# A change to a kernel

A Trainium2 kernel in raw Bass. Each change is traced through the code before it is run; then its result is given, and at the end why.

## The inputs

From the reference program:

~~~python
D_MODEL = 2048
BATCH = 1
SEQ = 256
DEPTH = 1
MIX_WIDTH = D_MODEL
ATTN_WIDTH = MIX_WIDTH // 2
CONV_WIDTH = MIX_WIDTH - ATTN_WIDTH
N_HEADS = 8
HEAD_DIM = ATTN_WIDTH // N_HEADS
QK_DIM = HEAD_DIM // 2
CONV_K = 3
D_FF = ((8 * D_MODEL + 3 * 256 - 1) // (3 * 256)) * 256
N_BUCKETS = 32
MAX_DISTANCE = 128
Q_BLOCK = 128
NORM_EPS = 1e-6
SUBLN_EPS = 1e-5
IN_COLS = 3 * ATTN_WIDTH + 3 * CONV_WIDTH
N_META = 16
HEAD_DIM_2 = 64
RWKV_HEADS = 16
RWKV_WIDTH = RWKV_HEADS * HEAD_DIM_2
FOX_HEADS = 16
FOX_WIDTH = FOX_HEADS * HEAD_DIM_2
DECAY_LORA = 96
AAA_LORA = 96
GATE_LORA = 256
D_FF_2 = -(-8 * D_MODEL // (3 * 256)) * 256
RMS_EPS = 1e-6
GN_EPS = 64e-5
ATTN_SCALE = HEAD_DIM_2 ** -0.5
RWKV_SPLITS = (RWKV_WIDTH, 2 * RWKV_WIDTH, 3 * RWKV_WIDTH,
               3 * RWKV_WIDTH + DECAY_LORA, 3 * RWKV_WIDTH + DECAY_LORA + AAA_LORA)
RWKV_COLS = 3 * RWKV_WIDTH + DECAY_LORA + AAA_LORA + GATE_LORA
FOX_SPLITS = (FOX_WIDTH, 2 * FOX_WIDTH, 3 * FOX_WIDTH)
def setup_inputs(seed=0):
    out = dict(first_inputs(seed))
    for name, value in second_inputs(seed + 1).items():
        if name != "x":
            out[name + "_2"] = value
    return out
def setup_inputs(seed=0):
    import zlib
    import numpy as np
    out = dict(_drawn_inputs(seed))
    spreads = {}
    factors = {'lambda_q1': 3.548,
     'lambda_q2': 56.63,
     'norm1_g_2': 2.999,
     'rwkv_w2_2': 8.0,
     'rwkv_a0_2': 7.363,
     'rwkv_k_k_2': 64.0,
     'rwkv_k_a_2': 5.288,
     'rwkv_gn_w_2': 30.381,
     'rwkv_gn_b_2': 64.0,
     'fox_q_norm_g_2': 8.0,
     'fox_k_norm_g_2': 8.0,
     'norm2_g_2': 8.0}
    for name, (base, spread) in spreads.items():
        noise = np.random.default_rng([zlib.crc32(name.encode()), seed]).standard_normal(out[name].shape)
        drawn = base * np.exp(spread * noise) if base else spread * noise
        out[name] = __import__('jax').numpy.asarray(drawn.astype(out[name].dtype))
    for name, factor in factors.items():
        out[name] = (out[name] * factor).astype(out[name].dtype)
    return out
~~~

## The kernel

This version passes the check below. Parts that the changes do not touch are left out, as marked.

~~~python
import math
from contextlib import ExitStack
import numpy as np
import concourse.bass as bass
from concourse import mybir
P = 128
D = 2048
SEQ = 256
META = 16
TOK = META + SEQ
KT = D // P
FF = 5632
FT = FF // P
HEADS = 8
HD = 128
QK = 64
# ... lines 17 to 19 left out
CT = 1024 // P
LANES = 16
RHD = 64
LORA = 96
RWKV_COLS = 3 * 1024 + 2 * LORA + 256
FOX0 = RWKV_COLS
# ... lines 26 to 31 stand in the diff
MASKED = -1e30
DECAY_SCALE = -math.exp(-0.5)
RMS_EPS = 1e-6
SUBLN_EPS = 1e-5
# ... lines 36 to 40 left out
AX = mybir.AxisListType.X
def constants():
# ... lines 43 to 54 left out
    def sums(n):
# ... lines 56 to 90 left out
class Order:
    def __init__(self, sem, steps):
        self.sem, self.steps, self.next = sem, {s: n + 1 for n, s in enumerate(steps)}, 0
        assert len(self.steps) == len(steps)
    def did(self, step):
        self.next += 1
        assert self.steps[step] == self.next, (step, self.steps[step], self.next)
        return self.sem, 1
    def after(self, step):
        return self.sem, self.steps[step]
class Linear:
# ... lines 102 to 107 stand in the diff
        self.t1 = first_tile + iters * tiles_per_iter
def transformer_pair_kernel(nc, a, out, table_at):
    ctx = ExitStack()
    with ctx:
        sb = lambda name, shape, dt=F32: ctx.enter_context(nc.sbuf_tensor(name, shape, dt))
        sem = lambda name: ctx.enter_context(nc.semaphore(name))
        w_raw = sb("w_raw", [P, RAW, UNIT_K, UNIT_C])
        w_hi = sb("w_hi", [P, 2, UNIT_K, UNIT_C], F32R)
        w_lo = sb("w_lo", [P, 2, UNIT_K, UNIT_C], F32R)
        act_hi = sb("act_hi", [P, KT, TOK], F32R)
        act_lo = sb("act_lo", [P, KT, TOK], F32R)
# ... lines 119 to 121 left out
        T = {n: tab[:, b:e] for n, (b, e) in table_at.items() if e <= n_tab}
        vec = sb("vec", [P, 2, P])
        rstd = sb("rstd", [P, TOK])
        inv = sb("inv", [P, TOK])
        ones = sb("ones", [P, P])
        lam = sb("lam", [P, 8])
        lam_in = sb("lam_in", [P, 4, QK])
        small = sb("small", [P, 64])
        small2 = sb("small2", [RHD, 2, TOK])
# ... lines 131 to 133 left out
        psum = ctx.enter_context(nc.psum_tensor("psum", [P, 8, 512], F32))
# ... lines 135 to 142 left out
        line_dram = nc.dram_tensor("bias_lines", [HEADS, P, SEQ + P], F32, kind="Internal").ap()
        ident = T["ident"]
        G_PRE, G_POST, G_FPRE, G_FPOST, G_CONV, W_CONV, G_SUBLN = 0, 16, 32, 48, 64, 72, 96
        (G_N1, G_N2, V_A0, V_KK, V_KA, V_RK, V_GNW, V_GNB, MU_RKV, MU_W, MU_A, MU_G, G_FQ,
         G_FK) = 0, 16, 32, 40, 48, 56, 64, 72, 80, 104, 105, 106, 108, 109
        def va(col):
            return vec[:, 0, col:col + 1]
        def vb(col):
            return vec[:, 1, col:col + 1]
        X = slice(META, TOK)
        def cols(w, kt0, col, step, width=UNIT_C):
            v = w.rearrange("(k p) n -> p k n", p=P)
            def src(i):
# ... lines 156 to 161 stand in the diff
                return v[:, bass.ds(i, 1), :, col:col + UNIT_C].rearrange("p i k n -> p (i k) n")
            return src
        w_in, w_out, w_down = a["w_in"][0], a["w_out"][0], a["w_down"][0]
        w_in2, w_o2 = a["w_in_2"][0], a["w_o_2"][0]
# ... lines 166 to 174 stand in the diff
            ("down", 11, [rows(w_down, c * UNIT_C) for c in range(4)], 0),
            ("rkv", 6, [cols(w_in2, k, 0, UNIT_C) for k in full], 4),
            ("lora", 1, [cols(w_in2, k, 3072, 0, 448) for k in full], 4),
            ("fox", 6, [cols(w_in2, k, FOX0, UNIT_C) for k in full], 4),
            ("gates", 8, [cols(w_in2, k, GATE0, UNIT_C) for k in full], 4),
            ("branch", 4, [cols(w, k, 0, UNIT_C) for w in (w_a2, w_b2) for k in (0, 4)], 8),
            ("w_o", 4, [cols(w_o2, k, 0, UNIT_C) for k in full], 4),
# ... lines 182 to 194 stand in the diff
        extra_ready = [sem(f"extra_ready{n}") for n in range(RAW)]
        hi_ready = sem("hi_ready")
        lo_ready = sem("lo_ready")
        unit_used = sem("unit_used")
        acc_done = sem("acc_done")
        acc_free = sem("acc_free")
        act_hi_ready = sem("act_hi_ready")
        act_lo_ready = sem("act_lo_ready")
# ... lines 203 to 249 left out
        def unit_mm(lin, i, s, tiles, k0, tok, start, stop, first_of_bank=None):
# ... lines 251 to 253 left out
            for m, (dst, c, wd, place) in enumerate(tiles):
                if start and place is not None and place >= 0:
                    wait(pe, acc_free, lin.t0 + lin.tiles * i + place - 3)
                for k in range(UNIT_K):
                    w1, w0 = w_hi[:, s % 2, k, c:c + wd], w_lo[:, s % 2, k, c:c + wd]
                    x1, x0 = act_hi[:, k0 + k, tok], act_lo[:, k0 + k, tok]
# ... lines 260 to 262 left out
                    mm = pe.matmul(dst, w0, x1, start=False, stop=stop and k == UNIT_K - 1,
                                   skip_group_check=True)
                if m == len(tiles) - 1:
                    mm.then_inc(unit_used, 1)
                elif stop and place != -1:
                    mm.then_inc(acc_done, 1)
        def wait_tile(lin, i, g, m):
            if m == 3:
# ... lines 271 to 277 stand in the diff
                    f()
        def stream_act(lin, hooks={}, after_unit={}):
            def body(i):
                for s in range(len(lin.units)):
# ... lines 282 to 287 left out
        def stream_dve(lin, evac, hooks={}):
# ... lines 289 to 303 left out
        def stream_pe(lin, tok, hooks={}, widths=(P,) * 4, ks=None):
# ... lines 305 to 307 left out
            def body(i):
                for s in range(n):
                    run_hooks(hooks, i, s)
                    g, k = divmod(s, size)
                    c = np.cumsum((0,) + widths)
                    tiles = [(psum[0:widths[m], m, 0:ntok], int(c[m]), widths[m], 4 * g + m)
                             for m in range(4)]
                    if lin.extra:
                        tiles = [(psum[0:96, 4, 0:ntok], UNIT_C - 96, 96, -1)] + tiles
# ... lines 317 to 322 stand in the diff
                body(i, 1)
                body(i + 1, 0)
            body(steps - 2, 1)
            body(steps - 1, 0)
        def down_act(lin, act_base):
            def body(i, slot):
                if isinstance(i, int) and i < 2:
                    nc.scalar.wait_ge(unit_used, lin.u0)
                else:
                    nc.scalar.wait_ge(unit_used, lin.u0 + 4 * (i - 1))
                if isinstance(i, int) and i == 0:
                    nc.scalar.wait_ge(*hid_ready(lin))
                nc.scalar.activation(act_hi[:, 4 * slot:4 * slot + 4, X], hid[:, bass.ds(4 * i, 4), :],
                                     ACT.Copy).then_inc(act_hi_ready, 1)
# ... lines 337 to 370 left out
        def take_tiles(lin, i, g, dst, op1=None):
# ... lines 372 to 377 left out
            def evac(i, g):
                if g == 0:
                    take_tiles(lin, i, 0, lambda m: gate_n[:, m])
                else:
                    take_tiles(lin, i, 1, lambda m: up_n[:, m])
                    nc.vector.wait_ge(silu_done, n + i + 1)
                    nc.vector.wait_ge(acc_free, lin.t0 + 8 * i + 8)
                    nc.vector.tensor_tensor(hid[:, bass.ds(4 * i, 4), :], gate_s, up_n, ALU.mult) \
                        .then_inc(hid_done, 1)
# ... lines 387 to 417 left out
        def norm_inv(name, tok, bank=4):
            n = tok.stop - tok.start
            def f():
                nc.vector.wait_ge(mean_done, NORM[name] + 1)
                nc.vector.tensor_scalar(inv[:, tok], psum[:, bank, 0:n], 1.0 / D, RMS_EPS,
                                        ALU.mult, ALU.add).then_inc(var_done, 1)
                nc.vector.wait_ge(var_done, NORM[name] + 1)
                nc.vector.reciprocal(inv[:, tok], inv[:, tok]).then_inc(inv_done, 1)
            return f
        def norm_rstd(name, tok):
            def f():
                nc.scalar.wait_ge(inv_done, NORM[name] + 1)
                nc.scalar.activation(rstd[:, tok], inv[:, tok], ACT.Sqrt).then_inc(rstd_done, 1)
            return f
        ACT_BASE, at = {}, 0
        for n in ("w_in", "w_out", "ffn", "down", "rkv", "branch", "w_o", "ffn2", "down2"):
            ACT_BASE[n] = at
# ... lines 435 to 440 stand in the diff
            nc.scalar.activation(act_hi[:, k, tok], src, ACT.Copy,
                                 scale=1.0 if gain is None else gain).then_inc(act_hi_ready, 1)
        def part_lo(name, src, k, tok, gain=None):
            nc.vector.wait_ge(act_hi_ready, ACT_BASE[name] + k + 1)
            hi = act_hi[:, k, tok].bitcast(F32)
# ... lines 446 to 452 left out
        def parts_wait(name, units=4, per=4):
# ... lines 454 to 517 left out
        lines_out, bias_loaded = sem("lines_out"), [sem("bias_loaded0"), sem("bias_loaded1")]
# ... lines 519 to 629 left out
        def start_sp_lines():
            nc.sync.wait_ge(*start_dve.after(("line", HEADS - 1)))
            nc.sync.dma_start(line_dram[:, :, 0:SEQ + P - 1].rearrange("h p n -> p h n"), lines) \
                .then_inc(lines_out, 16)
        proj = area(0, 6 * CT, SEQ)
        q_t, k_t, v_t, gb_t, gc_t, hc_t = (proj[:, CT * n:CT * (n + 1)] for n in range(6))
        v_tok = area(12288, 2, 1024)
        bias = area(14336, 2, SEQ)
        s_buf = area(14848, 2, 768)
        e_buf = area(16384, 2, 768)
        wt_buf = area(17920, 2, 384)
        H = HEADS
        at_pe_steps = [("v", n) for n in range(4)]
        at_act_steps = [("v", n) for n in range(4)]
        at_dve_steps = []
        for i in range(H + 1):
            at_pe_steps += [("scores", i)] * (i < H)
            at_pe_steps += [("wt", i - 1), ("o", i - 1)] * (i > 0)
# ... lines 648 to 685 stand in the diff
                            r = slice(c * QK, (c + 1) * QK)
                            n = P * (b + 1)
                            mm = pe.matmul(psum[:, 2 * (i % 2) + c, P * b:P * b + n],
# ... lines 689 to 734 stand in the diff
                    if i >= 2:
                        s.wait_ge(*at_dve.after(("w", i - 2)))
                    for r in range(4):
                        b, c = divmod(r, 2)
                        n = P * (b + 1)
                        col = slice(2 * P * b + c * n, 2 * P * b + (c + 1) * n)
                        mm = s.activation(e_buf[:, i % 2, col], s_buf[:, i % 2, col], ACT.Exp,
# ... lines 742 to 868 stand in the diff
                for s, src in enumerate(lin.units):
                    u = lin.u0 + n * i + s
                    w = src(i)
                    wait(nc.sync, lo_ready, 2 * (u - RAW + 1))
                    nc.sync.dma_start(w_raw[:, s % RAW, :, :], w).then_inc(raw_ready[s % RAW], 16)
# ... lines 874 to 877 left out
        def down_sp(lin):
            def body(i):
                for s, src in enumerate(lin.units):
                    w = src(i)
                    nc.sync.wait_ge(lo_ready, 2 * (lin.u0 + 4 * i + s - RAW + 1))
                    nc.sync.dma_start(w_raw[:, s % RAW, :, :], w).then_inc(raw_ready[s % RAW], 16)
            with nc.sync.Fori(0, lin.iters) as i:
                body(i)
        def down_copy(lin):
            for m in range(KT):
                s, last = m // 4, m | 1
# ... lines 889 to 895 stand in the diff
        BLOCK2_IN = ("rkv", lambda k: vb(G_N1 + k), ALL)
        def take(lin, i, g, dst, tok, widths=(P,) * 4):
            n = tok.stop - tok.start
            for m in range(4):
                wait_tile(lin, i, g, m)
                w = widths[m]
                nc.vector.tensor_tensor(dst(m)[0:w], psum[0:w, m, 0:n], rstd[0:w, tok], ALU.mult) \
                    .then_inc(acc_free, 1)
# ... lines 904 to 1246 left out
                v.tensor_scalar(kf, a_t, 1.0, vb(V_KA + j), ALU.subtract, ALU.mult).then_inc(*D_("t1"))
# ... lines 1248 to 1489 left out
                v.tensor_scalar(fmx, fmx, -1.0, None, ALU.mult).then_inc(*D_("neg"))
# ... lines 1491 to 1609 left out
        def branch_evac(i, g):
# ... lines 1611 to 1613 left out
            for m in range(4):
                wait_tile(lin, i, g, m)
                dst = merged[:, bass.ds(4 * i + m, 1), :] if g == 0 else gated[:, m:m + 1]
                v.tensor_tensor(dst, psum[:, m:m + 1, 0:SEQ], gates[:, bass.ds(KT * g + 4 * i + m, 1), :],
                                ALU.mult).then_inc(acc_free, 1)
            if g == 1:
                v.wait_ge(acc_free, lin.t0 + 8 * i + 8)
                part = merged[:, bass.ds(4 * i, 4), :]
                v.tensor_tensor(part, part, gated, ALU.add).then_inc(merged_done, 1)
        def add_evac(i, g):
            lin, v = L["w_o"], nc.vector
            for m in range(4):
                wait_tile(lin, i, g, m)
                t = res[:, bass.ds(4 * i + m, 1), X]
                v.tensor_tensor(t, psum[:, m:m + 1, 0:SEQ], t, ALU.add).then_inc(acc_free, 1)
        def down2_add():
            lin = L["down2"]
            for m in range(KT):
                s, last = m // 4, m | 1
# ... lines 1633 to 1639 stand in the diff
            return acc_free, L["down2"].t1
        y_out = area(0, 2, D)
        end_pe, end_cp, stored = sem("end_pe"), [sem("end_act"), sem("end_dve")], sem("stored")
        def end_pe_work():
            for n in range(8):
                b, g = divmod(n, 4)
# ... lines 1646 to 1651 left out
        def end_copy(which):
            for n in range(which, 8, 2):
                b, g = divmod(n, 4)
                dst = y_out[:, b, g * 512:(g + 1) * 512]
                if which:
                    nc.vector.wait_ge(end_pe, n + 1)
                    nc.vector.tensor_copy(dst, psum[:, n, :]).then_inc(end_cp[1], 1)
                else:
                    nc.scalar.wait_ge(end_pe, n + 1)
                    nc.scalar.activation(dst, psum[:, n, :], ACT.Copy).then_inc(end_cp[0], 1)
# ... lines 1662 to 1667 left out
        block = ctx.enter_context(nc.Block())
        @block.sync
        def _(sp):
# ... lines 1671 to 1677 stand in the diff
            stream_sp(L["rkv"])
            stream_sp(L["lora"])
            rwkv_sp()
            stream_sp(L["fox"])
# ... lines 1682 to 1686 left out
            end_sp()
        @block.tensor
        def _(pe):
# ... lines 1690 to 1696 stand in the diff
            down_pe(L["down"], ACT_BASE["down"])
            post_pe(1)
            stream_pe(L["rkv"], ALL, both(parts_wait("rkv"), {3: [norm_mean("n1", ALL)]}))
# ... lines 1700 to 1710 left out
        def _(act):
            start_act_work()
            act.wait_ge(*start_dve.after("vec"))
            for k in range(KT):
                if k % 2 == 0:
                    act.wait_ge(*start_dve.after(("x", k)))
# ... lines 1717 to 1723 stand in the diff
                       ffn_silu(L["ffn"], 0))
            down_act(L["down"], ACT_BASE["down"])
            post_act(1, "fpost", L["down"].t1 - KT, *BLOCK2_IN)
# ... lines 1727 to 1732 left out
            act.wait_ge(acc_free, L["gates"].t1)
# ... lines 1734 to 1750 left out
        def _(v):
            start_dve_work()
            for k in range(KT):
                part_lo("w_in", res[:, k, X], k, X, va(G_PRE + k))
            lin = L["w_in"]
            def to_proj(i, g):
                if isinstance(i, int) and i == 0:
                    v.wait_ge(rstd_done, NORM["pre"] + 1)
                    v.wait_ge(lines_out, 16)
# ... lines 1760 to 1766 stand in the diff
            evac = ffn_evac(L["ffn"], 0)
            def ffn_take(i, g):
                if isinstance(i, int) and i == 0 and g == 0:
                    v.wait_ge(rstd_done, NORM["fpre"] + 1)
                evac(i, g)
# ... lines 1772 to 1775 left out
            def to_z(first, widths=(P,) * 4):
                def evac(i, g):
                    if first == 0 and isinstance(i, int) and i == 0:
                        v.wait_ge(rstd_done, NORM["n1"] + 1)
                    take(L["lora" if first else "rkv"], i, g,
                         lambda m: z[:, bass.ds(first + 4 * i + m, 1), 1:ZP], ALL, widths)
# ... lines 1782 to 1836 left out
~~~

## The check

Each version is built for the chip and then run in the instruction-level simulator with its race detector on. The run must end, and the outputs must be finite and agree with the reference within bounds. A version can fail by a data race, a semaphore race, a deadlock, NaN or inf, wrong values, a read of memory that it has not written, or a refusal by the build. The simulator fills memory that was never written with NaN and refuses most reads of bytes that still belong to an earlier tile. The race detector takes semaphore waits and drains, with what follows from them, as order. Queue order serves between TensorE's matmuls and transposes, except in the row-tile case below; on another engine it does not order a compute instruction's write after an earlier compute instruction's read, whatever the distance. It also counts as data races, when nothing orders them, two engines on one PSUM bank and 32-partition quadrant, reads included; two matmuls from different row tiles of one tiling mode into one bank and quadrant; and two Pool instructions in which different Q7 cores both read or both write the same 16 partitions, the cores being counted from each operand's start partition. A wait on an engine's compute instruction covers its earlier compute instructions. Most reads of SBUF or PSUM bytes last written under another tensor's name are refused, padding included.

## Change 1, to the kernel above

~~~diff
--- before.py
+++ after.py
@@ -26,6 +26,9 @@
 GATE0 = RWKV_COLS + 3 * 1024 + LANES
 UNIT_K = 4
 UNIT_C = 512
+SIDE_K = 8
+SIDE_C = 256
+SIDE_BANK = 6
 RAW = 4
 LAMBDA_INIT = 0.2
 ARENA = 19400
@@ -102,6 +105,7 @@
     def __init__(self, iters, units, first_unit, first_tile, tiles_per_iter):
         self.iters, self.units = iters, units
         self.u0, self.t0, self.tiles = first_unit, first_tile, tiles_per_iter
+        self.d0, self.whole = 0, True
         self.width = units[0](0).shape[2]
         self.extra = None
         self.u1 = first_unit + iters * len(units)
@@ -156,6 +160,11 @@
                 c = bass.ds(col + step * i, width) if step else slice(col, col + width)
                 return v[:, kt0:kt0 + UNIT_K, c]
             return src
+        def halves(w, blocks):
+            v = w.rearrange("(k p) n -> p k n", p=P)
+            def src(s):
+                return lambda i: v[:, 8 * s:8 * s + 8, blocks[i]:blocks[i] + SIDE_C]
+            return [src(0), src(1)]
         def rows(w, col):
             v = w.rearrange("(i k p) n -> p i k n", p=P, k=UNIT_K)
             def src(i):
@@ -166,9 +175,11 @@
         w_a2, w_b2, w_gu2, w_down2 = (a["w_branch_a_2"][0], a["w_branch_b_2"][0],
                                       a["w_gate_up_2"][0], a["w_down_2"][0])
         full = range(0, KT, UNIT_K)
-        W_OUT_K = (8, 12, 0, 4)
+        W_OUT_K = (0, 4, 8, 12)
+        CONV_BLOCKS = [4096 + SIDE_C * n for n in range(8)] + [3072 + SIDE_C * n for n in range(4)]
         plan = [
-            ("w_in", 12, [cols(w_in, k, 0, UNIT_C) for k in full], 4),
+            ("w_in", 6, [cols(w_in, k, 0, UNIT_C) for k in full], 4),
+            ("conv", 12, halves(w_in, CONV_BLOCKS), 2),
             ("w_out", 4, [cols(w_out, k, 0, UNIT_C) for k in W_OUT_K], 4),
             ("ffn", 11, [cols(a["w_gate"][0], k, 0, UNIT_C) for k in full]
              + [cols(a["w_up"][0], k, 0, UNIT_C) for k in full], 8),
@@ -182,13 +193,15 @@
             ("ffn2", 11, [cols(w_gu2, k, c, UNIT_C) for c in (0, FF) for k in full], 8),
             ("down2", 11, [rows(w_down2, c * UNIT_C) for c in range(4)], 0),
         ]
-        L, u, t = {}, 0, 0
+        L, u, t, d = {}, 0, 0, 0
         for name, iters, units, tiles in plan:
-            L[name] = Linear(iters, units, u, t, tiles)
-            u, t = L[name].u1, L[name].t1
+            lin = L[name] = Linear(iters, units, u, t, tiles)
+            lin.d0, lin.whole = d, tiles != 2
+            u, t = lin.u1, lin.t1
             if tiles == 0:
                 t += KT
-                L[name].t1 = t
+                lin.t1 = t
+            d += (lin.t1 - lin.t0) // 4 * 3 if lin.whole else (lin.t1 - lin.t0) // 2
         L["lora"].extra = [cols(w_in2, k, GATE0 - LANES, 0, 64) for k in full]
         L["lora"].width = UNIT_C
         raw_ready = [sem(f"raw_ready{n}") for n in range(RAW)]
@@ -271,7 +284,7 @@
                 size = len(lin.units) * 4 // max(lin.tiles, 4)
                 nc.vector.wait_ge(unit_used, lin.u0 + len(lin.units) * i + size * (g + 1))
             else:
-                nc.vector.wait_ge(acc_done, lin.t0 // 4 * 3 + lin.tiles // 4 * 3 * i + 3 * g + m + 1)
+                nc.vector.wait_ge(acc_done, lin.d0 + lin.tiles // 4 * 3 * i + 3 * g + m + 1)
         def run_hooks(hooks, i, s):
             if isinstance(i, int) and i == 0:
                 for f in hooks.get(s, ()):
@@ -317,6 +330,81 @@
                     k0 = ks[s] if ks else UNIT_K * k
                     unit_mm(lin, i, s, tiles, k0, tok, k == 0, k == size - 1)
             repeat(nc.tensor, lin.iters, body)
+        def side_view(t, n):
+            return t[:, n].rearrange("p k c -> p (k c)").rearrange("p (k c) -> p k c", c=SIDE_C)
+        def side_sp(lin):
+            for i in range(lin.iters):
+                for s in range(2):
+                    u = lin.u0 + 2 * i + s
+                    nc.sync.wait_ge(lo_ready, 2 * (u - RAW + 1))
+                    nc.sync.dma_start(side_view(w_raw, u % RAW), lin.units[s](i)) \
+                        .then_inc(raw_ready[u % RAW], 16)
+        def side_hi(lin, u, h):
+            if h == 0:
+                nc.scalar.wait_ge(raw_ready[u % RAW], 16 * (u // RAW + 1))
+                nc.scalar.wait_ge(unit_used, u - 1)
+            nc.scalar.activation(w_hi[:, u % 2, 2 * h:2 * h + 2], w_raw[:, u % RAW, 2 * h:2 * h + 2],
+                                 ACT.Copy).then_inc(hi_ready, 1)
+        def side_lo(lin, u, h):
+            nc.vector.wait_ge(hi_ready, 2 * u + h + 1)
+            nc.vector.tensor_tensor(w_lo[:, u % 2, 2 * h:2 * h + 2], w_raw[:, u % RAW, 2 * h:2 * h + 2],
+                                    w_hi[:, u % 2, 2 * h:2 * h + 2].bitcast(F32),
+                                    ALU.subtract).then_inc(lo_ready, 1)
+        def side_mm(lin, u, q, tok):
+            pe, i, (m, part) = nc.tensor, (u - lin.u0) // 2, divmod(q, 2)
+            s = (u - lin.u0) % 2
+            if q == 0:
+                pe.wait_ge(lo_ready, 2 * u + 2)
+            if s == 0 and part == 0:
+                pe.wait_ge(acc_free, lin.t0 + 2 * i + m - 1)
+            hi, lo = side_view(w_hi, u % 2), side_view(w_lo, u % 2)
+            dst = psum[:, SIDE_BANK + m, 0:tok.stop - tok.start]
+            for k in range(4 * part, 4 * part + 4):
+                w1, w0 = hi[:, k, m * P:(m + 1) * P], lo[:, k, m * P:(m + 1) * P]
+                x1, x0 = act_hi[:, SIDE_K * s + k, tok], act_lo[:, SIDE_K * s + k, tok]
+                last = s == 1 and k == SIDE_K - 1
+                pe.matmul(dst, w1, x1, start=s == 0 and k == 0, stop=False, skip_group_check=True)
+                pe.matmul(dst, w1, x0, start=False, stop=False, skip_group_check=True)
+                mm = pe.matmul(dst, w0, x1, start=False, stop=last, skip_group_check=True)
+            if q == 3:
+                mm.then_inc(unit_used, 1)
+            elif s == 1 and q == 1:
+                mm.then_inc(acc_done, 1)
+        def side_pe(lin, tok):
+            for u in range(lin.u0, lin.u1):
+                for q in range(4):
+                    side_mm(lin, u, q, tok)
+                    yield
+        def side_act(lin):
+            side_hi(lin, lin.u0, 0)
+            side_hi(lin, lin.u0, 1)
+            for u in range(lin.u0, lin.u1):
+                for q in range(4):
+                    if q < 2 and u + 1 < lin.u1:
+                        side_hi(lin, u + 1, q)
+                    yield
+        def side_dve(lin, evac):
+            side_lo(lin, lin.u0, 0)
+            side_lo(lin, lin.u0, 1)
+            for u in range(lin.u0, lin.u1):
+                i, s = divmod(u - lin.u0, 2)
+                for q in range(4):
+                    if q == 0 and s == 0 and i > 0:
+                        nc.vector.wait_ge(unit_used, u)
+                        evac(i - 1, 1)
+                    if q in (1, 2) and u + 1 < lin.u1:
+                        side_lo(lin, u + 1, q - 1)
+                    if q == 3 and s == 1:
+                        nc.vector.wait_ge(acc_done, lin.d0 + i + 1)
+                        evac(i, 0)
+                    yield
+            nc.vector.wait_ge(unit_used, lin.u1)
+            evac(lin.iters - 1, 1)
+        def beside(side):
+            def go(n=None):
+                while n != 0 and next(side, "end") != "end":
+                    n = n and n - 1
+            return go
         def down_steps(eng, steps, body):
             body(0, 0)
             with eng.Fori(1, steps - 2, 2) as i:
@@ -435,6 +523,7 @@
             at += L[n].iters if n.startswith("down") else KT
         PREV = {"w_out": "w_in", "ffn": "w_out", "rkv": "down", "branch": "gates", "w_o": "branch",
                 "ffn2": "w_o"}
+        PREV["w_out"] = "conv"
         def part_hi(name, src, k, tok, gain=None):
             if k == 0 and name in PREV:
                 nc.scalar.wait_ge(unit_used, L[PREV[name]].u1)
@@ -648,38 +737,36 @@
             at_act_steps += [("exp", i)] * (i < H)
             at_act_steps += [("wt", i - 1), ("o", i - 1), ("osq", i - 1)] * (i > 0)
             if i < H:
-                at_dve_steps += [(n, i) for n in ("s0", "s", "max0", "max", "neg", "conv1", "conv2",
+                at_dve_steps += [(n, i) for n in ("s0", "s", "max0", "max", "neg",
                                                   "rsum", "rlam", "t0", "t", "w0", "w")]
-        at_pe_steps += ["csum", "osum"] + [("spread", h) for h in range(H)]
-        at_act_steps += ["csq", "crstd", "orstd"]
-        at_dve_steps += ["cvar", "cinv", "ovar", "oinv"] + [("c", j) for j in range(CT)] \
-            + [("a", j) for j in range(CT)]
+        at_pe_steps += ["osum"] + [("spread", h) for h in range(H)] + ["csum"]
+        at_act_steps += ["orstd"] + [("csq", n) for n in range(CT // 2)] + ["crstd"]
+        at_dve_steps += ["ovar", "oinv"] + [("a", j) for j in range(CT)] \
+            + [(f"conv{t}", j) for j in range(CT) for t in (1, 2)] + ["cvar", "cinv"] \
+            + [("c", j) for j in range(CT)]
         at_pe = Order(sem("attn_pe"), at_pe_steps)
         at_act = Order(sem("attn_act"), at_act_steps)
         at_dve = Order(sem("attn_dve"), at_dve_steps)
-        at_pool = Order(sem("attn_pool"), ["z", "y", "c"])
+        at_pool = Order(sem("attn_pool"), ["z", "y"] + [("c", n) for n in range(CT // 2)])
         mx, sums, rs = small[:, 0:8], small[:, 8:16], small[:, 16:24]
-        rows_sm = inv[0:H, 0:SEQ]
-        def mixer_sp():
-            nc.sync.wait_ge(lines_out, 16)
-            for h in range(H):
-                if h >= 2:
-                    nc.sync.wait_ge(*at_dve.after(("s", h - 2)))
-                line = line_dram[h]
-                src = bass.AP(tensor=line.tensor, offset=line.offset + P - 1,
-                              ap=[[SEQ + P - 1, P], [1, SEQ]])
-                nc.sync.dma_start(bias[:, h % 2], src).then_inc(bias_loaded[h % 2], 16)
-        def mixer_pe():
+        rows_sm = small2[0:H, 0, 0:SEQ]
+        CONV_DST = [gc_t, hc_t, gb_t]
+        def mixer_pe(side):
             pe = nc.tensor
+            pe.wait_ge(*start_dve.after(("line", H - 1)))
+            side(2)
             pe.wait_ge(acc_free, L["w_in"].t1)
             for n in range(4):
                 for j in range(4):
                     b, h = divmod(4 * n + j, H)
-                    mm = pe.transpose(psum[:, 4 + n, j * P:(j + 1) * P], v_t[:, h, b * P:(b + 1) * P], ident)
+                    mm = pe.transpose(psum[:, n, j * P:(j + 1) * P], v_t[:, h, b * P:(b + 1) * P], ident)
                 mm.then_inc(*at_pe.did(("v", n)))
+            side(1)
             for i in range(H + 1):
                 if i < H:
-                    if i >= 2:
+                    if i < 2:
+                        pe.wait_ge(*at_act.after(("v", 2 * i + 1)))
+                    else:
                         pe.wait_ge(*at_dve.after(("s", i - 2)))
                     for b in range(2):
                         for c in range(2):
@@ -689,46 +776,55 @@
                                            q_t[r, i, b * P:(b + 1) * P], k_t[r, i, 0:n],
                                            start=True, stop=True)
                     mm.then_inc(*at_pe.did(("scores", i)))
+                    side(3)
                 if i > 0:
                     h = i - 1
                     pe.wait_ge(*at_dve.after(("w", h)))
-                    if h == 0:
-                        pe.wait_ge(*at_act.after(("v", 3)))
-                    if h >= 2:
-                        pe.wait_ge(*at_act.after(("osq", h - 2)))
                     w = s_buf[:, h % 2]
-                    wt = psum[:, 4 + h % 2]
+                    wt = psum[:, 4]
                     pe.transpose(wt[:, 0:P], w[:, 0:P], ident)
                     pe.transpose(wt[:, P:2 * P], w[:, P:2 * P], ident)
                     pe.transpose(wt[:, 2 * P:3 * P], w[:, 2 * P:3 * P], ident) \
                         .then_inc(*at_pe.did(("wt", h)))
+                    side(3)
                     pe.wait_ge(*at_act.after(("wt", h)))
-                    o, ws = psum[:, 6 + h % 2], wt_buf[:, h % 2]
+                    if h >= 1:
+                        pe.wait_ge(*at_act.after(("osq", h - 1)))
+                    o, ws = psum[:, 5], wt_buf[:, h % 2]
                     hc = slice(h * P, (h + 1) * P)
                     pe.matmul(o[:, 0:SEQ], v_tok[:, 0, hc], ws[:, 0:SEQ], start=True, stop=False,
                               skip_group_check=True)
                     pe.matmul(o[:, P:SEQ], v_tok[:, 1, hc], ws[:, SEQ:SEQ + P], start=False,
                               stop=True, skip_group_check=True).then_inc(*at_pe.did(("o", h)))
-            pe.wait_ge(*at_act.after("csq"))
-            for j in range(CT):
-                mm = pe.matmul(psum[:, 0, 0:SEQ], ones[:, :], gc_t[:, j], start=j == 0, stop=j == CT - 1)
-            mm.then_inc(*at_pe.did("csum"))
+                    side(3)
+            pe.wait_ge(*at_act.after(("osq", H - 1)))
             for h in range(H):
                 mm = pe.matmul(psum[0:H, 1, 0:SEQ], T["tile_to_row"][:, 7 - h:15 - h], k_t[:, h],
                                start=h == 0, stop=h == H - 1)
             mm.then_inc(*at_pe.did("osum"))
+            side(4)
             pe.wait_ge(*at_act.after("orstd"))
             for h in range(H):
                 if h >= 4:
                     pe.wait_ge(*at_dve.after(("a", h - 4)))
                 pe.matmul(psum[:, 2 + h % 4, 0:SEQ], ident[0:H, h:h + 1].broadcast_to([H, P]),
                           rows_sm, start=True, stop=True).then_inc(*at_pe.did(("spread", h)))
-        def mixer_act():
+                if h == 3:
+                    side(2)
+            side()
+            for j in range(CT):
+                if j % 2 == 0:
+                    pe.wait_ge(*at_act.after(("csq", j // 2)))
+                mm = pe.matmul(psum[:, 0, 0:SEQ], ones[:, :], gc_t[:, j], start=j == 0, stop=j == CT - 1)
+            mm.then_inc(*at_pe.did("csum"))
+        def mixer_act(side):
             s = nc.scalar
+            side(2)
             for n in range(4):
                 s.wait_ge(*at_pe.after(("v", n)))
-                s.activation(v_tok[:, n // 2, (n % 2) * 512:(n % 2 + 1) * 512], psum[:, 4 + n, :],
+                s.activation(v_tok[:, n // 2, (n % 2) * 512:(n % 2 + 1) * 512], psum[:, n, :],
                              ACT.Copy).then_inc(*at_act.did(("v", n)))
+            side(1)
             for i in range(H + 1):
                 if i < H:
                     s.wait_ge(*at_dve.after(("neg", i)))
@@ -742,127 +838,161 @@
                                           bias=mx[:, 4 * (i % 2) + r:4 * (i % 2) + r + 1],
                                           accum_out=sums[:, 4 * (i % 2) + r:4 * (i % 2) + r + 1])
                     mm.then_inc(*at_act.did(("exp", i)))
+                    side(3)
                 if i > 0:
                     h = i - 1
                     s.wait_ge(*at_pe.after(("wt", h)))
-                    s.activation(wt_buf[:, h % 2], psum[:, 4 + h % 2, 0:384], ACT.Copy) \
+                    s.activation(wt_buf[:, h % 2], psum[:, 4, 0:384], ACT.Copy) \
                         .then_inc(*at_act.did(("wt", h)))
+                    side(3)
                     s.wait_ge(*at_pe.after(("o", h)))
-                    s.activation(q_t[:, h], psum[:, 6 + h % 2, 0:SEQ], ACT.Copy) \
+                    s.activation(q_t[:, h], psum[:, 5, 0:SEQ], ACT.Copy) \
                         .then_inc(*at_act.did(("o", h)))
-                    s.activation(k_t[:, h], psum[:, 6 + h % 2, 0:SEQ], ACT.Square) \
+                    s.activation(k_t[:, h], psum[:, 5, 0:SEQ], ACT.Square) \
                         .then_inc(*at_act.did(("osq", h)))
-            s.wait_ge(*at_pool.after("c"))
-            s.activation(gc_t, gb_t, ACT.Square).then_inc(*at_act.did("csq"))
+                    side(3)
+            side(4)
+            s.wait_ge(*at_dve.after("oinv"))
+            s.activation(rows_sm, rows_sm, ACT.Sqrt).then_inc(*at_act.did("orstd"))
+            side()
+            for j in range(CT):
+                s.wait_ge(*at_dve.after(("a", j)))
+                if j == 0:
+                    s.wait_ge(unit_used, L["conv"].u1 - 1)
+                s.activation(act_hi[:, j, X], v_t[:, j], ACT.Copy).then_inc(act_hi_ready, 1)
+            for n in range(CT // 2):
+                s.wait_ge(*at_pool.after(("c", n)))
+                s.wait_ge(*at_dve.after(("conv2", 2 * n + 1)))
+                s.activation(gc_t[:, 2 * n:2 * n + 2], gb_t[:, 2 * n:2 * n + 2], ACT.Square) \
+                    .then_inc(*at_act.did(("csq", n)))
             s.wait_ge(*at_dve.after("cinv"))
             s.activation(rstd[:, X], inv[:, X], ACT.Sqrt).then_inc(*at_act.did("crstd"))
-            s.wait_ge(*at_dve.after("oinv"))
-            s.activation(rows_sm, rows_sm, ACT.Sqrt).then_inc(*at_act.did("orstd"))
-            for n, (o, j) in enumerate([("c", j) for j in range(CT)] + [("a", j) for j in range(CT)]):
-                s.wait_ge(*at_dve.after((o, j)))
-                if o == "c":
-                    part_hi("w_out", hc_t[:, j], CT + j, X) if n else part_hi0("w_out", hc_t[:, j], CT + j)
-                else:
-                    part_hi("w_out", v_t[:, j], j, X)
-        def part_hi0(name, src, k):
-            nc.scalar.wait_ge(unit_used, L[PREV[name]].u1)
-            nc.scalar.activation(act_hi[:, k, X], src, ACT.Copy).then_inc(act_hi_ready, 1)
-        def mixer_dve():
+            s.wait_ge(unit_used, L["conv"].u1)
+            for j in range(CT):
+                s.wait_ge(*at_dve.after(("c", j)))
+                s.activation(act_hi[:, CT + j, X], hc_t[:, j], ACT.Copy).then_inc(act_hi_ready, 1)
+        def mixer_dve(side):
             v = nc.vector
-            for i in range(H):
-                v.wait_ge(*at_pe.after(("scores", i)))
-                v.wait_ge(bias_loaded[i % 2], 16 * (i // 2 + 1))
-                if i >= 2:
-                    v.wait_ge(*at_pe.after(("wt", i - 2)))
-                q = 4 * (i % 2)
-                sb_, eb = s_buf[:, i % 2], e_buf[:, i % 2]
-                s0 = sb_[:, 0:256].rearrange("p (c k) -> p c k", c=2)
-                s1 = sb_[:, 256:768].rearrange("p (c k) -> p c k", c=2)
-                pair = psum[:, 2 * (i % 2):2 * (i % 2) + 2]
-                p0 = pair[:, :, 0:P]
-                p1 = pair[:, :, P:P + SEQ]
-                b1 = bias[:, i % 2].unsqueeze(1)
-                v.scalar_tensor_tensor(out=s0, in0=p0, scalar=QK ** -0.5,
-                                       in1=b1[:, :, P:SEQ].broadcast_to([P, 2, P]),
-                                       op0=ALU.mult, op1=ALU.add).then_inc(*at_dve.did(("s0", i)))
-                v.scalar_tensor_tensor(out=s1, in0=p1, scalar=QK ** -0.5,
-                                       in1=b1.broadcast_to([P, 2, SEQ]),
-                                       op0=ALU.mult, op1=ALU.add).then_inc(*at_dve.did(("s", i)))
-                v.wait_ge(*at_dve.after(("s0", i)))
-                v.tensor_reduce(mx[:, q:q + 2], s0, AX, ALU.max).then_inc(*at_dve.did(("max0", i)))
-                v.wait_ge(*at_dve.after(("s", i)))
-                v.tensor_reduce(mx[:, q + 2:q + 4], s1, AX, ALU.max) \
-                    .then_inc(*at_dve.did(("max", i)))
-                v.wait_ge(*at_dve.after(("max", i)))
-                v.tensor_scalar(mx[:, q:q + 4], mx[:, q:q + 4], -1.0, None, ALU.mult) \
-                    .then_inc(*at_dve.did(("neg", i)))
-                if i == 0:
-                    v.wait_ge(*at_pool.after("y"))
+            side(3)
+            for i in range(H + 1):
+                if i < H:
+                    v.wait_ge(*at_pe.after(("scores", i)))
+                    v.wait_ge(bias_loaded[i % 2], 16 * (i // 2 + 1))
+                    if i >= 2:
+                        v.wait_ge(*at_pe.after(("wt", i - 2)))
+                    q = 4 * (i % 2)
+                    sb_, eb = s_buf[:, i % 2], e_buf[:, i % 2]
+                    s0 = sb_[:, 0:256].rearrange("p (c k) -> p c k", c=2)
+                    s1 = sb_[:, 256:768].rearrange("p (c k) -> p c k", c=2)
+                    pair = psum[:, 2 * (i % 2):2 * (i % 2) + 2]
+                    p0 = pair[:, :, 0:P]
+                    p1 = pair[:, :, P:P + SEQ]
+                    b1 = bias[:, i % 2].unsqueeze(1)
+                    v.scalar_tensor_tensor(out=s0, in0=p0, scalar=QK ** -0.5,
+                                           in1=b1[:, :, P:SEQ].broadcast_to([P, 2, P]),
+                                           op0=ALU.mult, op1=ALU.add).then_inc(*at_dve.did(("s0", i)))
+                    v.scalar_tensor_tensor(out=s1, in0=p1, scalar=QK ** -0.5,
+                                           in1=b1.broadcast_to([P, 2, SEQ]),
+                                           op0=ALU.mult, op1=ALU.add).then_inc(*at_dve.did(("s", i)))
+                    v.wait_ge(*at_dve.after(("s0", i)))
+                    v.tensor_reduce(mx[:, q:q + 2], s0, AX, ALU.max).then_inc(*at_dve.did(("max0", i)))
+                    v.wait_ge(*at_dve.after(("s", i)))
+                    v.tensor_reduce(mx[:, q + 2:q + 4], s1, AX, ALU.max) \
+                        .then_inc(*at_dve.did(("max", i)))
+                    v.wait_ge(*at_dve.after(("max", i)))
+                    v.tensor_scalar(mx[:, q:q + 4], mx[:, q:q + 4], -1.0, None, ALU.mult) \
+                        .then_inc(*at_dve.did(("neg", i)))
+                    side(3)
+                    v.wait_ge(*at_act.after(("exp", i)))
+                    v.reciprocal(rs[:, q:q + 4], sums[:, q:q + 4]).then_inc(*at_dve.did(("rsum", i)))
+                    v.wait_ge(*at_dve.after(("rsum", i)))
+                    v.tensor_scalar(rs[:, q + 1:q + 4:2], rs[:, q + 1:q + 4:2], lam[:, 4:5], None,
+                                    ALU.mult).then_inc(*at_dve.did(("rlam", i)))
+                    v.wait_ge(*at_dve.after(("rlam", i)))
+                    v.tensor_scalar(eb[:, P:2 * P], eb[:, P:2 * P], rs[:, q + 1:q + 2], None, ALU.mult) \
+                        .then_inc(*at_dve.did(("t0", i)))
+                    v.tensor_scalar(eb[:, 512:768], eb[:, 512:768], rs[:, q + 3:q + 4], None, ALU.mult) \
+                        .then_inc(*at_dve.did(("t", i)))
+                    v.wait_ge(*at_dve.after(("t0", i)))
+                    v.scalar_tensor_tensor(out=sb_[:, 0:P], in0=eb[:, 0:P], scalar=rs[:, q:q + 1],
+                                           in1=eb[:, P:2 * P], op0=ALU.mult, op1=ALU.subtract) \
+                        .then_inc(*at_dve.did(("w0", i)))
+                    v.wait_ge(*at_dve.after(("t", i)))
+                    v.scalar_tensor_tensor(out=sb_[:, P:3 * P], in0=eb[:, 256:512],
+                                           scalar=rs[:, q + 2:q + 3],
+                                           in1=eb[:, 512:768], op0=ALU.mult, op1=ALU.subtract) \
+                        .then_inc(*at_dve.did(("w", i)))
+                    side(0 if i == 0 else 6)
+            side(6)
+            v.wait_ge(*at_pe.after("osum"))
+            v.tensor_scalar(rows_sm, psum[0:H, 1, 0:SEQ], 1.0 / HD, SUBLN_EPS, ALU.mult, ALU.add) \
+                .then_inc(*at_dve.did("ovar"))
+            v.wait_ge(*at_dve.after("ovar"))
+            v.reciprocal(rows_sm, rows_sm).then_inc(*at_dve.did("oinv"))
+            side(4)
+            for j in range(CT):
+                v.wait_ge(*at_pe.after(("spread", j)))
+                v.scalar_tensor_tensor(out=v_t[:, j], in0=q_t[:, j], scalar=lam[:, 5:6],
+                                       in1=psum[:, 2 + j % 4, 0:SEQ], op0=ALU.mult,
+                                       op1=ALU.mult).then_inc(*at_dve.did(("a", j)))
+                if j == 3:
+                    side(2)
+            v.wait_ge(*at_pool.after("y"))
+            for j in range(CT):
                 for tap in (1, 2):
                     if tap == 2:
-                        v.wait_ge(*at_dve.after(("conv1", i)))
-                    v.scalar_tensor_tensor(out=gc_t[:, i, tap:SEQ], in0=hc_t[:, i, 0:SEQ - tap],
-                                           scalar=va(W_CONV + CT * (2 - tap) + i),
-                                           in1=gc_t[:, i, tap:SEQ], op0=ALU.mult, op1=ALU.add) \
-                        .then_inc(*at_dve.did((f"conv{tap}", i)))
-                v.wait_ge(*at_act.after(("exp", i)))
-                v.reciprocal(rs[:, q:q + 4], sums[:, q:q + 4]).then_inc(*at_dve.did(("rsum", i)))
-                v.wait_ge(*at_dve.after(("rsum", i)))
-                v.tensor_scalar(rs[:, q + 1:q + 4:2], rs[:, q + 1:q + 4:2], lam[:, 4:5], None,
-                                ALU.mult).then_inc(*at_dve.did(("rlam", i)))
-                v.wait_ge(*at_dve.after(("rlam", i)))
-                v.tensor_scalar(eb[:, P:2 * P], eb[:, P:2 * P], rs[:, q + 1:q + 2], None, ALU.mult) \
-                    .then_inc(*at_dve.did(("t0", i)))
-                v.tensor_scalar(eb[:, 512:768], eb[:, 512:768], rs[:, q + 3:q + 4], None, ALU.mult) \
-                    .then_inc(*at_dve.did(("t", i)))
-                v.wait_ge(*at_dve.after(("t0", i)))
-                v.scalar_tensor_tensor(out=sb_[:, 0:P], in0=eb[:, 0:P], scalar=rs[:, q:q + 1],
-                                       in1=eb[:, P:2 * P], op0=ALU.mult, op1=ALU.subtract) \
-                    .then_inc(*at_dve.did(("w0", i)))
-                v.wait_ge(*at_dve.after(("t", i)))
-                v.scalar_tensor_tensor(out=sb_[:, P:3 * P], in0=eb[:, 256:512],
-                                       scalar=rs[:, q + 2:q + 3],
-                                       in1=eb[:, 512:768], op0=ALU.mult, op1=ALU.subtract) \
-                    .then_inc(*at_dve.did(("w", i)))
+                        v.wait_ge(*at_dve.after(("conv1", j)))
+                    v.scalar_tensor_tensor(out=gc_t[:, j, tap:SEQ], in0=hc_t[:, j, 0:SEQ - tap],
+                                           scalar=va(W_CONV + CT * (2 - tap) + j),
+                                           in1=gc_t[:, j, tap:SEQ], op0=ALU.mult, op1=ALU.add) \
+                        .then_inc(*at_dve.did((f"conv{tap}", j)))
+                if j % 2:
+                    side(1)
+            side()
+            for j in range(CT):
+                part_lo_n("w_out", v_t[:, j], j, j)
             v.wait_ge(*at_pe.after("csum"))
             v.tensor_scalar(inv[:, X], psum[:, 0, 0:SEQ], 1.0 / 1024, RMS_EPS, ALU.mult, ALU.add) \
                 .then_inc(*at_dve.did("cvar"))
             v.wait_ge(*at_dve.after("cvar"))
             v.reciprocal(inv[:, X], inv[:, X]).then_inc(*at_dve.did("cinv"))
-            v.wait_ge(*at_pe.after("osum"))
             v.wait_ge(*at_act.after("crstd"))
-            v.tensor_scalar(rows_sm, psum[0:H, 1, 0:SEQ], 1.0 / HD, SUBLN_EPS, ALU.mult, ALU.add) \
-                .then_inc(*at_dve.did("ovar"))
-            v.wait_ge(*at_dve.after("ovar"))
-            v.reciprocal(rows_sm, rows_sm).then_inc(*at_dve.did("oinv"))
             for j in range(CT + 3):
                 if j < CT:
                     v.scalar_tensor_tensor(out=hc_t[:, j], in0=gb_t[:, j], scalar=va(G_CONV + j),
                                            in1=rstd[:, X], op0=ALU.mult, op1=ALU.mult) \
                         .then_inc(*at_dve.did(("c", j)))
                 if j >= 3:
-                    part_lo_n("w_out", hc_t[:, j - 3], CT + j - 3, j - 3)
-            for j in range(CT + 3):
-                if j < CT:
-                    v.wait_ge(*at_pe.after(("spread", j)))
-                    v.scalar_tensor_tensor(out=v_t[:, j], in0=q_t[:, j], scalar=lam[:, 5:6],
-                                           in1=psum[:, 2 + j % 4, 0:SEQ], op0=ALU.mult,
-                                           op1=ALU.mult).then_inc(*at_dve.did(("a", j)))
-                if j >= 3:
-                    part_lo_n("w_out", v_t[:, j - 3], j - 3, CT + j - 3)
+                    part_lo_n("w_out", hc_t[:, j - 3], CT + j - 3, CT + j - 3)
+        def conv_evac(i, m):
+            dst = CONV_DST[i // 4][:, 2 * (i % 4) + m]
+            nc.vector.tensor_tensor(dst, psum[:, SIDE_BANK + m, 0:SEQ], rstd[:, X], ALU.mult) \
+                .then_inc(acc_free, 1)
         def part_lo_n(name, src, k, nth):
             nc.vector.wait_ge(act_hi_ready, ACT_BASE[name] + nth + 1)
             nc.vector.tensor_tensor(act_lo[:, k, X], src, act_hi[:, k, X].bitcast(F32),
                                     ALU.subtract).then_inc(act_lo_ready, 1)
         def mixer_pool():
             g = nc.gpsimd
-            g.wait_ge(acc_free, L["w_in"].t1)
+            g.wait_ge(lines_out, 16)
+            for h in range(H):
+                if h >= 2:
+                    g.wait_ge(*at_dve.after(("s", h - 2)))
+                line = line_dram[h]
+                src = bass.AP(tensor=line.tensor, offset=line.offset + P - 1,
+                              ap=[[SEQ + P - 1, P], [1, SEQ]])
+                g.dma_start(bias[:, h % 2], src).then_inc(bias_loaded[h % 2], 16)
+            g.wait_ge(acc_free, L["conv"].t0 + 16)
             g.tensor_tensor(hc_t, gc_t, hc_t, ALU.mult).then_inc(*at_pool.did("z"))
             g.wait_ge(*at_pool.after("z"))
             w2 = vec[:, 0, W_CONV + 2 * CT:W_CONV + 3 * CT].unsqueeze(2).broadcast_to([P, CT, SEQ])
             g.tensor_tensor(gc_t, hc_t, w2, ALU.mult).then_inc(*at_pool.did("y"))
-            g.wait_ge(*at_dve.after(("conv2", H - 1)))
-            g.tensor_tensor(gb_t, gc_t, gb_t, ALU.mult).then_inc(*at_pool.did("c"))
+            for n in range(CT // 2):
+                c = slice(2 * n, 2 * n + 2)
+                g.wait_ge(*at_dve.after(("conv2", 2 * n + 1)))
+                g.wait_ge(acc_free, L["conv"].t0 + 16 + 2 * n + 2)
+                g.tensor_tensor(gb_t[:, c], gc_t[:, c], gb_t[:, c], ALU.mult) \
+                    .then_inc(*at_pool.did(("c", n)))
         def stream_sp_first(lin, between):
             n = len(lin.units)
             def body(i):
@@ -889,7 +1019,7 @@
                 if last % 4 == 3:
                     nc.vector.wait_ge(unit_used, lin.u1 - 3 + s)
                 else:
-                    nc.vector.wait_ge(acc_done, lin.t0 // 4 * 3 + 3 * s + last % 4 + 1)
+                    nc.vector.wait_ge(acc_done, lin.d0 + 3 * s + last % 4 + 1)
                 nc.vector.tensor_copy(f_out[:, m], down_out(m)).then_inc(acc_free, 1)
         ALL = slice(0, TOK)
         PIECES = [slice(0, META), slice(META, META + P), slice(META + P, TOK)]
@@ -1633,7 +1763,7 @@
                 if last % 4 == 3:
                     nc.vector.wait_ge(unit_used, lin.u1 - 3 + s)
                 else:
-                    nc.vector.wait_ge(acc_done, lin.t0 // 4 * 3 + 3 * s + last % 4 + 1)
+                    nc.vector.wait_ge(acc_done, lin.d0 + 3 * s + last % 4 + 1)
                 nc.vector.tensor_tensor(res[:, m, X], down_out(m), res[:, m, X], ALU.add) \
                     .then_inc(acc_free, 1)
         def final_ready(k):
@@ -1671,7 +1801,7 @@
             start_sp()
             start_sp_late()
             stream_sp_first(L["w_in"], start_sp_lines)
-            mixer_sp()
+            side_sp(L["conv"])
             stream_sp(L["w_out"])
             stream_sp(L["ffn"])
             down_sp(L["down"])
@@ -1690,7 +1820,7 @@
             start_pe_work()
             stream_pe(L["w_in"], X, both(parts_wait("w_in"),
                                          {1: [start_lines_pe], 3: [norm_mean("pre", X)]}))
-            mixer_pe()
+            mixer_pe(beside(side_pe(L["conv"], X)))
             stream_pe(L["w_out"], X, parts_wait("w_out"), ks=W_OUT_K)
             post_pe(0)
             stream_pe(L["ffn"], X, both(parts_wait("ffn"), {3: [norm_mean("fpre", X)]}))
@@ -1717,7 +1847,7 @@
                 part_hi("w_in", res[:, k, X], k, X, va(G_PRE + k))
             stream_act(L["w_in"], {1: [norm_square("pre", X)],
                                    4: [start_act_lambda, norm_rstd("pre", X)]})
-            mixer_act()
+            mixer_act(beside(side_act(L["conv"])))
             stream_act(L["w_out"])
             post_act(0, "post", L["w_out"].t0, "ffn", lambda k: va(G_FPRE + k), X)
             stream_act(L["ffn"], {1: [norm_square("fpre", X)], 4: [norm_rstd("fpre", X)]},
@@ -1760,7 +1890,7 @@
                 take_tiles(lin, i, g, lambda m: proj[:, bass.ds(4 * i + m, 1), :])
             stream_dve(lin, to_proj, {2: [norm_sum("pre", X)], 3: [start_dve_lines],
                                       4: [norm_inv("pre", X)]})
-            mixer_dve()
+            mixer_dve(beside(side_dve(L["conv"], conv_evac)))
             stream_dve(L["w_out"], lambda i, g: copy_tiles(
                 L["w_out"], i, g, lambda m: f_out[:, bass.ds(4 * i + m, 1), :]))
             post_dve(0, "post", lambda k: va(G_POST + k), "ffn", lambda k: va(G_FPRE + k), X)
~~~

### Trace

1. Hunks in order.
   - Constants: `SIDE_K`, `SIDE_C`, `SIDE_BANK = 6`.
   - `Linear`: new `d0`, `whole`.
   - `halves`: DRAM views of `w_in`.
   - Plan: `w_in` 12→6 trips, new `conv` of 12 trips, `W_OUT_K`, and `d0` for `acc_done`.
   - `wait_tile`: uses `d0`.
   - `side_*` generators: `w_raw`, `w_hi`, `w_lo`, banks 6 and 7, stream semaphores.
   - `PREV["w_out"]`.
   - Mixer orders, `rows_sm` moved to `small2`, bias DMAs moved to Pool, PSUM banks renumbered.
   - Mixer bodies with `side(n)` calls; Pool's last product in four parts.
   - `down_copy`, `down2_add`: use `d0`.
   - Block calls.

2. Counts. `w_in` has u 0..23 and t 0..23. `conv` has u 24..47 and t 24..47. `w_out` starts at u 48, t 48, as before with 12 trips of 4. `acc_done`: `w_in` gives 3 per 4 tiles, so 18. `conv` increments only at `s == 1 and q == 1`, once a trip, so 12. `w_out.d0` is 18 + 24 // 2 = 30, which matches. For `down`, `lin.t1 = t` is set before `d +=`, giving 12 for 16 tiles. The printed waits agree.

3. Columns. `w_in` trips cover 0..3071, which are q, k and v. `CONV_BLOCKS` gives 4096..5119 (gc), 5120..6143 (hc), 3072..4095 (gb). `CONV_DST = [gc_t, hc_t, gb_t]` is indexed with `i // 4` and tile `2 * (i % 4) + m`. Trip 0 writes gc 0 and 1, trip 5 hc 2 and 3, trip 11 gb 6 and 7. The source is [128, 8, 256] and `side_view` of [128, 4, 512] is [128, 8, 256]. The splits copy halves of the same flat layout.

4. Weight slots. Unit 24 uses raw slot 0, and ACT waits for `16 * (24 // 4 + 1)` = 112, its seventh load. SP loads u=28 after `lo_ready >= 50`, both halves of u=24. `side_hi` of u waits `unit_used >= u - 1`, so u−2 has left slot u%2. `side_lo` gets that and the raw load through `hi_ready`. PE waits `lo_ready >= 2 * u + 2`. Unit 47 works alike, and unit 48 follows in slot 0 of both rings.

5. Do banks 6 and 7 get rewritten too early? Tile 2i+m waits `acc_free >= t0 + 2i + m - 1`, so tile 2i+m−2 is evacuated. At i=5, m=0: 33 means tiles 24..32 are out, and local tile 8 is number 32. Evacuation m=0 follows `acc_done >= d0 + i + 1`, with PE then in bank 7. Evacuation m=1 follows `unit_used`. Earlier line work is covered by `start_dve.after(("line", H - 1))`.
   Does accumulation survive the interleaving? The first matmul of each tile alone has `start`, and no other group enters banks 6 and 7. The Trainium skill's PSUM page confines the clearing to the bank's written quadrants, so the other banks' starts leave the sums alone.

6. Can the interleaving deadlock? Number the quanta p = 4(u−24)+q, 96 in all. PE at a multiple of 8 needs DVE to have done p of them; at a unit start otherwise, p−1; at q=2 with s=0, p−1. DVE at step d needs ACT and PE counts of at most d. ACT at q=0 needs PE count of at most a.
   - Counts on entry: PE 2 before `v`, 3 before scores 0; ACT 2 and 3; DVE 3 before s0.
   - For i ≥ 1, PE reaches scores i at 9i−3, wt i−1 at 9i, o i−1 at 9i+3. ACT has exp i, wt, o at the same counts. DVE has `neg` i at 9i−3 and `w` i at 9i, then runs to 9i+6.
   - PE wt i−1 at 9i needs `w` i−1, done at 9i−9. DVE `w` i at 9i needs exp i at 9i−3. Every wait points to an equal or lower count, and at equal counts the chain scores → neg → exp → w and w → wt → o has no loop.
   - Middle, i=4: scores 4 at 33, exp 4 at 33, w 4 at 36, wt 3 at 36.

7. Tail of that count. All three stand at 75 for osum. ACT reaches 79 and waits `oinv`, which DVE issues at 75. PE waits `orstd` at 79. PE issues spread 0..3, then `side(2)` runs p=79 and p=80, where 80 needs `evac(9, 0)` by DVE. DVE does a0..a3 after those spreads, then `side(2)` with step 79 containing that evacuation. DVE step 80 waits only for PE's p=79. Spread 4 then waits a0, done. No cycle.
   `go` stops after n yields, and None drains the generator, which also runs the last `evac(11, 1)`.

8. Does Pool block? z needs `acc_free >= 40`, reached by `evac(7, 1)` at DVE step 64, before DVE waits `y` past 81. Part n needs conv2 of 2n+1 and `acc_free >= 42 + 2n`. gb tiles 2n and 2n+1 are conv trip 8+n, ending at that count. DVE never waits for part n before draining `side()`.
   The bias loads come first on Pool, each slot after `("s", h - 2)`. DVE's s of h−2 had itself waited for that slot's load, so one slot's semaphore has one DMA in flight. They need scores only through 5, which need nothing from Pool's later work.

9. Mixer banks. v transposes use 0..3 after `acc_free >= 24`. Scores 0 waits v1 (banks 0, 1), scores 1 waits v3 (banks 2, 3), which also covers `v_tok` for o0 now that the old h=0 wait is gone. Later scores wait s of i−2. wt in bank 4: PE waits ACT's copy of wt h before o h, hence before wt h+1. o in bank 5 waits osq h−1. osum in bank 1 comes after w7, so s6 is done. Spreads use 2..5, freed by s7, wt7 and osq7; from h=4 by a h−4. csum in bank 0 is also past s6.

10. Orders. DVE issues ovar, oinv, a, conv1/conv2 by j, cvar, cinv, c, matching its list. ACT: orstd, csq 0..3, crstd. PE: osum, spreads, csum. Each `did` assertion holds.

11. Activations. ACT overwrites `act_hi` 0..7 after `unit_used >= 47`. Unit 47 is s=1 and reads only k 8..15. `act_hi` 8..15 waits 48. DVE's `act_lo` writes follow through `act_hi_ready`, whose nth is j, then CT+j−3 for the c parts: 0..15 in ACT's order. `W_OUT_K = (0, 4, 8, 12)` matches.

12. Is bank 0 safe at the start of `w_out`? The first unit needs only the a parts, which DVE makes before it reads bank 0 in `cvar`; `acc_free >= 45` holds already. However, unit 48 also needs `w_lo`, written by `stream_dve(L["w_out"])` after `mixer_dve`. The exact wait is in left-out lines of `unit_mm`, but its first tile's matmuls read `w0`, so it must cover that split. That wait covers the earlier `cvar`.

13. SBUF reuse. `rows_sm` is [8, 256] of `small2`, within [64, 2, 272], written by ovar before oinv, Sqrt and the spreads read it. csq writes `gc_t` after Pool's part and conv2. c writes `hc_t` after crstd; csq's wait on conv2 puts DVE's own earlier reads behind it. c reads gb after Pool's parts through the same wait. crstd writes `rstd` after cinv, behind all conv evacuations. `inv` is rewritten after `rstd_done`. a writes `v_t` after spreads, which follow the transposes, and `q_t` is complete through osum.

14. Legality. Pool touches SBUF only, and its DMA neither transposes nor reads PSUM. The conv output is 256 fp32, within one bank. DVE evacuation takes one PSUM input. No tensor grows.

15. No fault is found. The riskiest access is PE's first `w_out` write into bank 0 beside `cvar`, closed by the `w_lo` dependence. Next is `act_hi[:, j, X]` during unit 47, closed by `s.wait_ge(unit_used, L["conv"].u1 - 1)`. What remains is the left-out code that may depend on the old `w_in` size. The forecast is a pass.

Verdict before the run: it passes the check (chance of passing: 83 in 100).

### Result

The version passed the check. It also gave the right result on a Trainium2 chip.

## Why change 1 passed

A near version deadlocked:

~~~text
DeadlockException: Deadlock detected!
simulate(): machine quiescent with 54 timeline(s) still parked — deadlock:
  core 0 I-11969: parked on SemWait { wait: SyncWait { sync_type: semaphore, id: 110, ant_name: Some("unit_used"), wait_mode: sem_ge_imm, wait_value: Some(45), wait_reg: None }, receive_overhead_ns: 8 }
  core 0 I-13797: parked on SemWait { wait: SyncWait { sync_type: semaphore, id: 139, ant_name: Some("attn_pe"), wait_mode: sem_ge_imm, wait_value: Some(34), wait_reg: None }, receive_overhead_ns: 7 }
[cut]
~~~

From that version to this one:

~~~diff
--- before.py
+++ after.py
@@ -930,5 +930,5 @@
             v.wait_ge(*at_dve.after("ovar"))
             v.reciprocal(rows_sm, rows_sm).then_inc(*at_dve.did("oinv"))
-            side(2)
+            side(4)
             for j in range(CT):
                 v.wait_ge(*at_pe.after(("spread", j)))
~~~

The easiest place to break is the tail of the three hand-interleaved streams. In `mixer_pe`, 79 quanta are done before `orstd`; after spread 3, `side(2)` runs quanta 79 and 80. Quantum 80 starts unit 44 and waits `acc_free` for `lin.t0 + 2 * i + m - 1` = 24 + 20 - 1 = 43. The nineteenth conv evacuation supplies that count: `evac(9, 0)` in DVE's step 79.

DVE has run 75 steps when it issues `oinv`. With `side(4)` it reaches 79, makes a0 to a3, and its next `side(2)` runs steps 79 and 80. The evacuation therefore precedes DVE's wait for spread 4.

In the near version `side(2)` stands there. DVE has then run only steps 0 to 78 when it waits for spread 4. `at_pe_steps` puts spread 4 at 34, the printed `attn_pe` value. PE issues spread 4 only after quantum 80. The other printed wait, `unit_used` at 45, is likely ACT's `side_hi(lin, u + 1, q)` for unit 46, which needs unit 44 finished. The message does not print PE's own wait.

The deciding rule is in the code: each engine issues in order, and the two waits would need each other. The message confirms the deadlock.

The trace in hindsight. The forecast was right. Step 7 decided it: it places `evac(9, 0)` in DVE step 79, before the wait for spread 4, and that is the exact edge the near version loses. Step 6 is false at its ends. "`w` i−1, done at 9i−9" gives 0 for i=1, but w0 comes at count 6. "wt i−1 at 9i" gives 72 for i=8, but wt7 comes at 69 and o7 at 72, with `w` 7 at 63. Both still point to lower counts. Step 12 infers the bank 0 order at the start of `w_out` from left-out lines of `unit_mm`, and step 15 leaves left-out users of the old `w_in` size open; the pass settles both for the check, and the separately reported chip result was right.

To carry over. When one stream is interleaved by hand into another on several engines, count the quanta each engine has finished at every cross-engine wait, the tail included. An evacuation that frees a bank must be issued before its engine waits for work queued behind that bank's next use.
